# A change to a kernel

A Trainium2 kernel in raw Bass. Each change is traced through the code before it is run; then its result is given, and at the end why.

## The inputs

From the reference program:

~~~python
D_MODEL = 1024
BATCH = 1
SEQ = 256
DEPTH = 1
ATT_Q_HEADS = 8
ATT_KV_HEADS = 2
ATT_HEAD_DIM = 64
WINDOW = 128
ATT_BLOCK = 128
GLA_HEADS = 4
GLA_DK = 64
GLA_DV = 128
GLA_GATE_RANK = 16
GLA_GATE_NORMALIZER = 16.0
GLA_CHUNK = 64
N_EXPERTS = 32
TOP_K = 4
D_EXPERT = 1024
SWIGLU_LIMIT = 7.0
SWIGLU_ALPHA = 1.702
MOE_BLOCK = 128
NORM_EPS = 1e-6
ATT_WIDTH = ATT_Q_HEADS * ATT_HEAD_DIM
ATT_KV_WIDTH = ATT_KV_HEADS * ATT_HEAD_DIM
GLA_K_WIDTH = GLA_HEADS * GLA_DK
GLA_V_WIDTH = GLA_HEADS * GLA_DV
MIX_WIDTH = ATT_WIDTH + GLA_V_WIDTH
IN_SPLITS = (ATT_WIDTH, ATT_KV_WIDTH, ATT_KV_WIDTH, GLA_K_WIDTH, GLA_K_WIDTH, GLA_V_WIDTH, GLA_V_WIDTH, GLA_GATE_RANK)
IN_WIDTH = 2 * ATT_WIDTH + 2 * ATT_KV_WIDTH + 2 * GLA_K_WIDTH + 2 * GLA_V_WIDTH + GLA_GATE_RANK - ATT_WIDTH
HEAD_DIM = 64
NSA_HEADS = 4
NSA_W = NSA_HEADS * HEAD_DIM
NSA_CMP_LEN = 32
NSA_CMP_STRIDE = 16
NSA_CMP_HIDDEN = 256
NSA_SEL_BLOCK = 64
NSA_TOPN = 16
NSA_WINDOW = 512
MOBA_HEADS = 4
BIG = 1e9
def setup_inputs(seed=0):
    out = dict(first_inputs(seed))
    for name, value in second_inputs(seed + 1).items():
        if name != "x":
            out[name + "_2"] = value
    for name, value in third_inputs(seed + 2).items():
        if name != "x":
            out[name + "_3"] = value
    return out
def setup_inputs(seed=0):
    import zlib
    import numpy as np
    out = dict(_drawn_inputs(seed))
    spreads = {}
    factors = {'g_post_mix': 2.821,
     'g_post_ffn': 5.619,
     'sinks': 3.042,
     'b_mlp1': 4.62,
     'b_mlp2': 5.574,
     'c_3': 8.0,
     'w_ada_3': 8.0,
     'b_ada_3': 8.0,
     'norm1_3': 8.0,
     'norm2_3': 8.0,
     'w_in_3': 8.0,
     'w_ret_o_3': 8.0,
     'q_norm_3': 8.0,
     'kv_norm_3': 8.0,
     'w_uq_3': 8.0,
     'w_ukv_3': 8.0,
     'w_mla_o_3': 8.0,
     'w_out_3': 8.0,
     'w_grp_3': 8.0,
     'b_grp_3': 64.0,
     'w_exp_3': 8.0,
     'b_exp_3': 64.0,
     'w1_3': 8.0,
     'w3_3': 8.0,
     'w2_3': 8.0,
     'final_norm_3': 7.933}
    for name, (base, spread) in spreads.items():
        noise = np.random.default_rng([zlib.crc32(name.encode()), seed]).standard_normal(out[name].shape)
        drawn = base * np.exp(spread * noise) if base else spread * noise
        out[name] = __import__('jax').numpy.asarray(drawn.astype(out[name].dtype))
    for name, factor in factors.items():
        out[name] = (out[name] * factor).astype(out[name].dtype)
    return out
~~~

## The kernel

This version passes the check below. Parts that the changes do not touch are left out, as marked.

~~~python
from contextlib import ExitStack
import numpy as np
import concourse.bass as bass
from concourse import mybir
F32 = mybir.dt.float32
ALU = mybir.AluOpType
ACT = mybir.ActivationFunctionType
AX = mybir.AxisListType
P = 128
S = 256
NT = S // P
D = 1024
KT = D // P
E1, F1 = 32, 1024
TOP1 = 4
E3, F3, G3, PG3 = 32, 256, 4, 8
# ... lines 17 to 20 left out
SLOTS = 3
SLAB = 4096
BANK = 512
PBANKS = 3
NEG = -1.0e30
FLOOR = -1.0e20
C1 = 64
# ... lines 28 to 33 stand in the diff
BLK, PART = 16, 4
NBLK, NPART = S // BLK, BLK // PART
STAGES = [
    ("ada1a", [2] * 4, 0), ("rel", [], 1), ("h1T", [], 4), ("in1", [2, 3, 2, 2, 2], 0), ("gate1", [], 1), ("flip", [], 5),
    ("ada1b", [2] * 8, 0), ("mix1T", [], 4), ("out1", [2, 2], 0), ("h2T", [], 4), ("route1", [], 1), ("gates1T", [], 1), ("rank1", [], 1),
# ... lines 39 to 43 left out
    ("mlaT", [], 4), ("mlao", [2, 2], 0), ("mergeT", [], 4), ("out3", [2, 2], 0),
    ("u2T", [], 4), ("route3", [], 1), ("rank3", [], 1),
]
def product_plan():
    first, end, first_slab, release, product, slab = {}, {}, {}, [], 0, 0
    for name, per_slab, extra in STAGES:
        first[name], first_slab[name] = product, slab
# ... lines 51 to 55 left out
        end[name] = product
    return first, end, first_slab, release
def constants():
# ... lines 59 to 77 left out
    before = np.broadcast_to((e[None, :] < e[:, None]).reshape(1, -1), (P, 1024))
# ... lines 79 to 98 left out
def landed_plan():
    at, out = [0] * SLOTS, []
# ... lines 101 to 105 left out
def build(nc, I, out, rel_scratch, dbg=None):
    first, end, first_slab, release = product_plan()
    landed = landed_plan()
    with ExitStack() as ctx:
        def sb(name, shape):
            return ctx.enter_context(nc.sbuf_tensor(name, shape, F32))
        def sem(name):
            return ctx.enter_context(nc.semaphore(name))
        ring = sb("ring", [P, SLOTS, SLAB])
        X = sb("X", [P, NT, D])
        H = sb("H", [P, NT, D])
# ... lines 117 to 128 left out
        ident = sb("ident", [P, P])
# ... lines 130 to 135 left out
        work = ctx.enter_context(nc.sbuf_tensor("work", [P, ROUNDS3 + 1], mybir.dt.int32))
# ... lines 137 to 142 left out
        scr = sb("scr", [P, 13312])
        ps = ctx.enter_context(nc.psum_tensor("ps", [P, 8, BANK], F32))
        def shaped(v, shape):
            names = "abcd"[:len(shape)]
            if len(shape) == 1:
                return v
            return v.rearrange(f"p ({' '.join(names)}) -> p {' '.join(names)}",
                               **{k: s for k, s in zip(names, shape)})
        def carve(base, *shape):
            n = int(np.prod(shape))
            assert base + n <= 13312, (base, shape)
            return shaped(scr[:, base:base + n], shape)
# ... lines 155 to 158 left out
        iota = rows[:, 1792:1792 + C]
# ... lines 160 to 173 left out
        slab_landed = [sem(f"slab_landed{i}") for i in range(SLOTS)]
        product_ready, product_free = sem("product_ready"), sem("product_free")
        consts_landed, first_landed = sem("consts_landed"), sem("first_landed")
        vec_landed = [sem(f"vec_landed{i}") for i in range(GVSLOTS)]
        vec_used = sem("vec_used")
        zeros_ready = sem("zeros_ready")
        rel_stored, rel_landed = sem("rel_stored"), sem("rel_landed")
        moe1_params_landed = sem("moe1_params_landed")
        block2_params_landed, tables_landed, before_landed = sem("block2_params"), sem("tables"), sem("before_landed")
        x_landed, stored = sem("x_landed"), sem("stored")
        dve_step, act_step = sem("dve_step"), sem("act_step")
        var_ready, std_ready = sem("var_ready"), sem("std_ready")
        cond_ready, h1_ready, abs_ready, glog_ready, loglog_ready = (sem(n) for n in (
            "cond_ready", "h1_ready", "abs_ready", "glog_ready", "loglog_ready"))
        mix_ready, h2_ready, route_shift, route_exp, gates_ready = (sem(n) for n in (
            "mix_ready", "h2_ready", "route_shift", "route_exp", "gates_ready"))
        m1 = {n: sem("m1_" + n) for n in (
            "listed", "pick", "pick_back", "gather", "gather_read", "back", "back_read", "up_read", "glu", "sig", "hidden", "turn",
            "turn_read", "down", "down_read", "scatter", "sum", "sum_read", "step")}
# ... lines 193 to 201 stand in the diff
            "y2_ready", "relu_ready", "x2_ready", "u1_ready", "cq_ready", "rope_ready"))
        ret_scores, ret_decayed, ret_out, ret_copied, ret_ready, mlarope_ready = (sem(n) for n in (
            "ret_scores", "ret_decayed", "ret_out", "ret_copied", "ret_ready", "mlarope_ready"))
        ret_gated, merge_ready, u2_ready, final_ready, mla_ready, convsilu_ready = (sem(n) for n in (
            "ret_gated", "merge_ready", "u2_ready", "final_ready", "mla_ready", "convsilu_ready"))
        att = {n: sem("att_" + n) for n in (
            "scores", "scores_read", "shift", "probs", "turned", "turned_copied", "out", "out_read", "sink")}
        lin = {n: sem("lin_" + n) for n in (
# ... lines 210 to 213 left out
        ada_bias, ada_quarters = scr[0:6 * D // P, 6144:6144 + P], carve(6272, P)
# ... lines 215 to 234 left out
        cmp1, cmp2, before = carve(9664, 32, 32), carve(10688, 32, 32), carve(11776, 32, 32)
        SEL, PROD = carve(9216, PASSES, E1), carve(10752, PASSES, E1)
        m1_slabs = [shaped(ring[:, j, :], (KT, BANK)) for j in range(3)] + [
# ... lines 238 to 263 left out
        RV, RG = carve(4096, NT, D), carve(6144, NT, D)
        RTMP = carve(8192, 2, 4, S)
        RT = carve(8192, 4, 2, S)
        CQ, CKV, KPE = carve(10240, NT, 384), carve(11008, NT, S), carve(11520, 2, S)
        CQT, CKVT = carve(12032, 3, S), carve(12800, 2, S)
        MG1, MG2 = carve(0, NT, D), MOD[:, 0:2, :]
        QNT, QPE, KNT, VV = carve(0, 8, S), carve(2048, 2, 4, S), carve(4096, 8, S), carve(9472, NT, D)
# ... lines 271 to 283 stand in the diff
            units.append((kind, tile, group, nk, width))
        for t in range(NT):
            for grp in range(2):
                unit("window", t, grp, P * (t + 1), 64)
# ... lines 288 to 322 left out
        def kpn(ap):
            return ap.rearrange("(k p) n -> p k n", p=P)
        def slot(s, k, n, off=0):
            return shaped(ring[:, s % SLOTS, off:off + k * n], (k, n))
        n_first, n_consts = 4, 28
        @block.sync
        def _(sp):
            at = [0]
            def slab():
                s = at[0]
                at[0] += 1
                if s >= SLOTS:
                    sp.wait_ge(product_ready, release[s - SLOTS])
                return s
            def load(s, dst, src):
                sp.dma_start(dst, src).then_inc(slab_landed[s % SLOTS], 16)
# ... lines 339 to 342 left out
            with nc.allow_non_contiguous_dma("short vectors"):
                for dst, src in ((cvec[:, 0, :], I["c"][0].rearrange("(p k) -> p k", k=KT)),
                                 (cvec[:, 1, :], I["c_3"][0].rearrange("(p k) -> p k", k=KT)),
                                 (ada_bias, I["b_ada"][0].rearrange("(n c) -> n c", c=P)), (ident[:, :], I["c_ident"])):
                    sp.dma_start(dst, src).then_inc(first_landed, 16)
            sp.dma_start(X[:, :, :], I["x"][0].rearrange("(a p) n -> p a n", p=P)).then_inc(x_landed, 16)
# ... lines 349 to 355 left out
            def expert_slab(e, j):
                cols_ = slice(BANK * j, BANK * (j + 1))
                sp.dma_start(b1row[32 * j:32 * j + 1, :], I["b_mlp1"][0][e:e + 1, cols_] if isinstance(e, int)
                             else I["b_mlp1"][0][bass.ds(e, 1), cols_]).then_inc(m1_landed[j], 16)
                sp.dma_start(m1_slabs[j], kpn(I["w_mlp1"][0][e][:, cols_])).then_inc(m1_landed[j], 16)
            sp.wait_ge(product_ready, end["out1"])
            for j in range(3):
                expert_slab(0, j)
            sp.wait_ge(h2_ready, 1)
            expert_slab(0, 3)
            sp.wait_ge(m1["listed"], 1)
            with sp.Fori(1, E1) as e:
                through = sp.value_load(work[0:1, bass.ds(e + (THROUGH - 1), 1)], min_val=1, max_val=PASSES)
                for j in range(4):
                    sp.wait_ge(m1_up[j // 2], through)
                    expert_slab(e, j)
            n_passes = sp.value_load(work[0:1, 0:1], min_val=E1, max_val=PASSES)
            sp.wait_ge(m1_up[1], n_passes)
# ... lines 374 to 392 left out
            for grp in range(2):
                s = slab()
                load(s, slot(s, 3, 768), kpn(I["w_uq_3"][0][:, 768 * grp:768 * (grp + 1)]))
                pe_cols = kpn(I["w_uq_3"][0]).rearrange("p k (h c) -> p k h c", h=8)
                for half in range(2):
                    dst = shaped(ring[:, s % SLOTS, 2304:3072], (3, 4, 64))[:, :, :, 32 * half:32 * half + 32]
# ... lines 399 to 401 left out
            s = slab()
            load(s, slot(s, 2, 2048), kpn(I["w_ukv_3"][0]))
            column_slabs(I["w_mla_o_3"][0], [0, 512, 1024])
            column_slabs(I["w_out_3"][0], [0, 512, 1024])
# ... lines 406 to 424 stand in the diff
        @block.gpsimd
        def _(pool):
            n = [0]
            def const(dst, src):
# ... lines 429 to 477 left out
            pool.dma_start(BIASR, bass.AP(rs.tensor, 0, [[1, P], [BANK, 8], [1, S]])).then_inc(rel_landed, 16)
# ... lines 479 to 486 left out
            pool.dma_start(before, I["c_before"].rearrange("p (a b) -> p a b", a=32)).then_inc(moe1_params_landed, 16)
            vector(4)
            vector(5)
            def expert_slab(e, j):
                pool.dma_start(m1_slabs[j], kpn(I["w_mlp2"][0][e][:, BANK * (j - 4):BANK * (j - 3)])).then_inc(m1_landed[j], 16)
# ... lines 492 to 494 left out
            with pool.Fori(1, E1) as e:
                through = pool.value_load(work[0:1, bass.ds(e + (THROUGH - 1), 1)], min_val=1, max_val=PASSES)
                pool.wait_ge(m1["down"], through)
                for j in (4, 5):
                    expert_slab(e, j)
            pool.wait_ge(m1["sum"], 1)
            pool.dma_start(cw2, I["nsa_cmp_w2_2"][0].rearrange("a (c p) n -> p a c n", p=P)).then_inc(block2_params_landed, 16)
            pool.dma_start(pww, kpn(I["conv_pw_w_2"][0])).then_inc(block2_params_landed, 16)
# ... lines 503 to 514 left out
        def _(pe):
# ... lines 516 to 521 left out
            def close(mm):
                mm.then_inc(product_ready, 1)
                done[0] += 1
            def weights(s):
                pe.wait_ge(slab_landed[s % SLOTS], landed[s])
            def mm_k(o, lhs, rhs, nk, begin=True, end=True):
                for k in range(nk):
                    mm = pe.matmul(o, lhs(k), rhs(k), start=begin and k == 0, stop=end and k == nk - 1)
                return mm
            def turn(src, dst_k=None):
# ... lines 532 to 568 left out
            def modulation(name, j, i):
                at = i - (4 if name == "ada1b" else 0)
# ... lines 571 to 699 left out
            w2 = slot(s + 2, KT, BANK)
# ... lines 701 to 749 left out
            def sum_bank(a, half):
                return ps[:, 4 + 2 * a + half, :]
# ... lines 752 to 755 left out
            def gather(n):
                pe.wait_ge(m1["pick"], n + 1)
                if not (isinstance(n, int) and n == 0):
                    pe.wait_ge(m1["gather_read"], n)
                for k in range(KT):
                    mm = mm_k(ps[:, 3, C1 * k:C1 * (k + 1)], lambda a: H[:, a, P * k:P * (k + 1)], lambda a: PICK[:, a, :], NT)
                mm.then_inc(m1["gather"], 1)
            def back(n):
                pe.wait_ge(m1["pick_back"], n + 1)
                for a in range(NT):
                    mm = pe.transpose(ps[:, 2, S + P * a:S + P * (a + 1)], PICKG[:, a, :, :].rearrange("p t c -> p (t c)"),
                                      ident[:, :])
                mm.then_inc(m1["back"], 1)
            def up(n, b, e):
# ... lines 770 to 786 left out
            def down(n, e):
                pe.wait_ge(m1["turn_read"], 2 * n + 2)
                pe.wait_ge(m1["back_read"], n + 1)
                for j in (4, 5):
                    pe.wait_ge(m1_landed[j], 16 * e + 16)
                for k in range(KT):
                    b, s_, c = k // 4, k // 2 % 2, k % 2
                    for s in range(2):
                        mm = pe.matmul(ps[C1 * s:C1 * (s + 1), 2, :], aT[:, 2 * b + c, C1 * s_:C1 * (s_ + 1)],
                                       m1_slabs[4 + s][:, k, :], start=k == 0, stop=k == KT - 1)
                mm.then_inc(m1["down"], 1)
            def scatter(n, last=False):
                pe.wait_ge(m1["down_read"], n + 1)
                for a in range(NT):
                    for half in range(2):
                        mm = pe.matmul(sum_bank(a, half), GPT[C1 * half:C1 * (half + 1), P * a:P * (a + 1)],
                                       YS[C1 * half:C1 * (half + 1), :], start=False, stop=last, skip_group_check=True)
                mm.then_inc(m1["sum" if last else "scatter"], 1)
# ... lines 805 to 819 left out
            pe.sem_inc(m1["scatter"], 1)
# ... lines 821 to 846 left out
            w1 = slot(s + 1, KT, 396)
# ... lines 848 to 999 left out
            turn(H)
            pe.wait_ge(product_free, end["u2T"])
            tokens(lambda k: wr3[:, k, :], G3 + E3)
            pe.wait_ge(product_free, end["route3"])
            pe.wait_ge(m3["zero"], 1)
            for a in range(NT):
                for half in range(2):
                    pe.matmul(sum_bank(a, half), ones[0:1, 0:P], zero_row, start=True, stop=False, skip_group_check=True)
            b = bank()
            for a in range(NT):
                pe.matmul(b[:, G3 * a:G3 * (a + 1)], tri[:, :], MASK3[:, a, :], start=True, stop=a == 0)
                if a == 1:
                    pe.matmul(b[:, G3:2 * G3], ones[:, 0:P], MASK3[:, 0, :], start=False, stop=True)
# ... lines 1013 to 1065 stand in the diff
            mm.then_inc(m3["sum"], 1)
        @block.scalar
        def _(act):
            done = [0]
            steps = [0]
            roots = [0]
            def step(ins):
                ins.then_inc(act_step, 1)
                steps[0] += 1
                act.wait_ge(act_step, steps[0])
            def product():
                g = done[0]
                act.wait_ge(product_ready, g + 1)
# ... lines 1079 to 1082 left out
            def two(b, n=S):
                return b[:, 0:2 * n].rearrange("p (c n) -> p c n", c=2)
# ... lines 1085 to 1126 left out
            def linear_attention(n, cum, LQb, KDb, LDb, dst, dv):
# ... lines 1128 to 1144 left out
                for a in range(NT):
                    act.activation(dst[:, a, :], ps[:, 4 + a, 0:4 * dv], ACT.Copy).then_inc(lin["read"], 1)
# ... lines 1147 to 1151 left out
            act.activation(csil[:, :, :], cvec[:, :, :], ACT.Silu).then_inc(cond_ready, 1)
# ... lines 1153 to 1197 left out
            def gathered(n):
                if not (isinstance(n, int) and n == 0):
                    act.wait_ge(m1_up[1], n)
                act.wait_ge(m1["gather"], n + 1)
                act.activation(XG, ps[:, 3, :].rearrange("p (k c) -> p k c", k=KT), ACT.Copy).then_inc(m1["gather_read"], 1)
            def way_back(n):
                act.wait_ge(m1["back"], n + 1)
                act.activation(GPT, ps[:, 2, S:2 * S], ACT.Copy).then_inc(m1["back_read"], 1)
            def gate(n, b):
                act.wait_ge(m1["glu"], 2 * n + b + 1)
                act.activation(sig[:, b, :], glu[:, b, :], ACT.Sigmoid, scale=1.702).then_inc(m1["sig"], 1)
            def turned_hidden(n, b):
                act.wait_ge(m1["turn"], 2 * n + b + 1)
                act.activation(aT[:, 2 * b:2 * b + 2, :], two(ps[:, 2 - b, :], P), ACT.Copy).then_inc(m1["turn_read"], 1)
            def outputs(n):
                act.wait_ge(m1["scatter"], n + 1)
                act.wait_ge(m1["down"], n + 1)
                act.activation(YS, ps[:, 2, :], ACT.Copy).then_inc(m1["down_read"], 1)
# ... lines 1216 to 1232 left out
            act.wait_ge(m1["sum"], 1)
            for a in range(NT):
                act.activation(Y[:, a, :].rearrange("p (c n) -> p c n", c=2), ps[:, 4 + 2 * a:6 + 2 * a, :], ACT.Copy)\
                    .then_inc(m1["sum_read"], 1)
# ... lines 1237 to 1270 left out
            act.activation(CTOK[:, :, :], CTOK[:, :, :], ACT.Silu).then_inc(convsilu_ready, 1)
# ... lines 1272 to 1301 left out
            for h in range(4):
                act.wait_ge(ret_out, h + 1)
                act.activation(Y[:, :, S * h:S * (h + 1)], two(ps[:, 6 + h % 2, :]), ACT.Copy).then_inc(ret_copied, 1)
# ... lines 1305 to 1313 left out
            for grp in range(2):
                for j in range(2):
                    read(QNT[:, 4 * grp + 2 * j:4 * grp + 2 * j + 2, :], two(product()))
                for j in range(2):
                    read(QPE[:, j, 2 * grp:2 * grp + 2, :], two(product()))
            for j in range(4):
                read(KNT[:, 2 * j:2 * j + 2, :], two(product()))
# ... lines 1321 to 1325 left out
            wide(H)
            root(2)
            turned()
            read(LR[:, :, :], two(product(), G3 + E3))
            act.wait_ge(route_shift, 2)
# ... lines 1331 to 1355 stand in the diff
                    .then_inc(m3["sum_read"], 1)
            root(2)
        @block.vector
        def _(dve):
# ... lines 1360 to 1362 left out
            def step(ins):
                ins.then_inc(dve_step, 1)
                steps[0] += 1
                dve.wait_ge(dve_step, steps[0])
            def tell(ins, signal, value):
                ins.then_inc(signal, 1)
                dve.wait_ge(signal, value)
# ... lines 1370 to 1394 left out
            def rms_modulate(src, shift, scale, stage, ready, value, mod_stage=None):
# ... lines 1396 to 1399 left out
                for a in range(NT):
                    ins = dve.scalar_tensor_tensor(H[:, a, :], src[:, a, :], rstd[:, a:a + 1], g, ALU.mult, ALU.mult)
# ... lines 1402 to 1409 left out
            def add_gated_norm(src, gate):
# ... lines 1411 to 1414 left out
                for a in range(NT):
                    ins = dve.scalar_tensor_tensor(src[:, a, :], src[:, a, :], rstd[:, a:a + 1], g, ALU.mult, ALU.mult)
# ... lines 1417 to 1437 left out
            def shift(u):
# ... lines 1439 to 1443 left out
                for pair in range(2):
                    ins = dve.scalar_tensor_tensor(
# ... lines 1446 to 1456 left out
            def finish(u):
# ... lines 1458 to 1461 left out
                    step(dve.tensor_tensor(st["sum"], st["sum"], st["sink"], ALU.add))
                else:
                    step(dve.tensor_scalar(st["sum"], st["sum"], 1e-30, None, ALU.max))
# ... lines 1465 to 1470 left out
                at = {"window": 256 * grp, "moba": 256, "mla": 512 * grp}.get(kind, 0)
# ... lines 1472 to 1483 left out
            def linear_attention(n, q, k, cum, LQb, KDb, LDb, AT):
                c4 = cum.rearrange("p c (b i) -> p c b i", i=BLK)
                step(dve.tensor_copy(LQb[:, :, 0, :], c4[:, :, 0, :]))
                for pair in range(2):
                    ins = dve.tensor_tensor(LQb[:, pair, 1:, :], c4[:, pair, 1:, :],
# ... lines 1489 to 1515 left out
                for h in range(2):
                    for pair in range(2):
                        rows_ = slice(64 * h, 64 * h + 64)
# ... lines 1519 to 1521 left out
                for b in range(1, NPART):
                    ins = dve.tensor_tensor(before_part[b - 1], before_part[b - 1], k4[:, :, :, 0:PART * b], ALU.mult)
                    step(ins) if b < NPART - 1 else tell(ins, lin["sub"], n + 1)
                for pair in range(2):
                    step(dve.tensor_tensor(ld4[pair], ld4[pair], later(q, pair), ALU.mult))
                    ins = dve.tensor_tensor(LDb[:, pair], LDb[:, pair], earlier(k, pair), ALU.mult)
# ... lines 1528 to 1531 left out
                for h in range(2):
                    for pair in range(2):
                        rows_ = slice(64 * h, 64 * h + 64)
                        ins = dve.tensor_tensor(QD[rows_, pair, :, h, :], q4[rows_, pair, :, :], LQb[rows_, pair, :, :], ALU.mult)
# ... lines 1536 to 1562 left out
            def log_sigmoid_sums(n, z, part, cum, factor):
                dve.wait_ge(loglog_ready, n)
                for c in range(2):
                    ins = dve.scalar_tensor_tensor(part[:, c, :], z[:, c, :], 0.0, part[:, c, :], ALU.min, ALU.subtract)
# ... lines 1567 to 1578 left out
            def ranks(dst, v, groups, n, c1, c2, order):
                shape = [P, groups, n, n] if groups > 1 else [P, n, n]
                ax = 2 if groups > 1 else 1
                other, own = v.unsqueeze(ax).to_broadcast(shape), v.unsqueeze(ax + 1).to_broadcast(shape)
# ... lines 1583 to 1623 left out
            def pick(n, astep):
                astep(dve.tensor_copy(rcur, RANK[:, :, n]))
                astep(dve.tensor_scalar(PICK[:, 0, :], slots, rcur[:, 0:1], None, ALU.is_equal))
                tell(dve.tensor_scalar(PICK[:, 1, :], slots, rcur[:, 1:2], None, ALU.is_equal), m1["pick"], n + 1)
            def pick_back(n, astep):
                astep(dve.tensor_copy(rcur2, RANK[:, :, n]))
                astep(dve.tensor_copy(gcur, GATE[:, :, n]))
                for a in range(NT):
                    ins = dve.tensor_scalar(PICKG[:, a, :, :], slots.unsqueeze(1).to_broadcast([P, 2, C1]), rcur2[:, a:a + 1],
                                            gcur[:, a:a + 1], ALU.is_equal, ALU.mult)
                    if a == 0:
                        astep(ins)
                tell(ins, m1["pick_back"], n + 1)
# ... lines 1637 to 1670 left out
            def expert_pass(n):
                own = [0]
# ... lines 1673 to 1684 left out
                    tell(dve.tensor_scalar(lin1[:, b, :], ps[:, b, 1:BANK:2], 7.0, -7.0, ALU.min, ALU.max), m1["up_read"],
                         2 * n + b + 1)
# ... lines 1687 to 1700 left out
            for kv in range(2):
                for r in range(2):
                    for jh in range(2):
                        hs = slice(64 * r, 64 * r + 64)
                        ins = dve.tensor_tensor(
# ... lines 1706 to 1715 left out
            for i in range(1, CONVW):
                for c in range(2):
                    ins = dve.scalar_tensor_tensor(CACC[:, c, :], CA[:, c, i:i + S], convw[:, c, i:i + 1], CACC[:, c, :],
# ... lines 1719 to 1744 left out
            dve.sem_inc(y2_ready, 1)
# ... lines 1746 to 1754 left out
            for r in (RQ, RK):
# ... lines 1756 to 1762 left out
                ins = dve.tensor_tensor(x2, x2, RTMP[:, 0], ALU.add)
# ... lines 1764 to 1773 left out
            for a in range(NT):
                step(dve.scalar_tensor_tensor(CQ[:, a, :], CQ[:, a, :], rstd[:, 2 * a:2 * a + 1], qn_row, ALU.mult, ALU.mult))
                ins = dve.scalar_tensor_tensor(CKV[:, a, :], CKV[:, a, :], rstd[:, 2 * a + 1:2 * a + 2], kvn_row, ALU.mult, ALU.mult)
# ... lines 1777 to 1802 left out
            dve.sem_inc(mla_ready, 1)
# ... lines 1804 to 1806 left out
            dve.wait_ge(product_free, end["out3"])
# ... lines 1808 to 1810 left out
            dve.wait_ge(product_free, end["route3"])
# ... lines 1812 to 1836 left out
            def passes(rank, mask, counted, groups, column, ready):
# ... lines 1838 to 1840 left out
                for r in range(ROUNDS):
                    step(dve.tensor_scalar(rank[:, :, groups * r:groups * (r + 1)], r0, -1.0 - C * r, None, ALU.add))
                step(dve.tensor_reduce(moment[:, 0:1], counted[:, NT * groups:(NT + 1) * groups], AX.X, ALU.max))
                step(dve.tensor_scalar(moment[:, 1:2], moment[:, 0:1], float(C), 1.0, ALU.is_gt, ALU.add))
                for r in range(2, ROUNDS):
                    step(dve.tensor_scalar(moment[:, 2:3], moment[:, 0:1], float(C * r), None, ALU.is_gt))
                    step(dve.tensor_tensor(moment[:, 1:2], moment[:, 1:2], moment[:, 2:3], ALU.add))
                step(dve.tensor_copy(work[:, column:column + 1], moment[:, 1:2]))
# ... lines 1849 to 1888 stand in the diff
                moments(X[:, a, :], a)
            inverse_roots(NT, 1e-6, square=True)
            g = vector()
            for a in range(NT):
                ins = dve.scalar_tensor_tensor(H[:, a, :], X[:, a, :], rstd[:, a:a + 1], g, ALU.mult, ALU.mult)
# ... lines 1894 to 1896 left out
            dve.sem_inc(final_ready, 1)
OUT_SHAPE = (1, S, D)
# ... lines 1899 to 1912 left out
~~~

## The check

Each version is built for the chip and then run in the instruction-level simulator with its race detector on. The run must end, and the outputs must be finite and agree with the reference within bounds. A version can fail by a data race, a semaphore race, a deadlock, NaN or inf, wrong values, a read of memory that it has not written, or a refusal by the build. The simulator fills memory that was never written with NaN and refuses most reads of bytes that still belong to an earlier tile.

## Change 1, to the kernel above

~~~diff
--- before.py
+++ after.py
@@ -28,6 +28,10 @@
 PASSES = E1 + TOP1 * S // C1
 C = 96
 ROUNDS = -(-S // C)
+SUBS = C // 32
+JOBS = 4
+TURNS = PG3 * SUBS // JOBS
+GROUP_STEPS = 4
 EXPERT_STEPS = 7
 OF_PASS, THROUGH = 1, 1 + PASSES
 ROUNDS3 = THROUGH + E1
@@ -193,9 +197,9 @@
         m1_up = [sem(f"m1_up{b}") for b in range(2)]
         m1_landed = [sem(f"m1_landed{i}") for i in range(6)]
         m3 = {n: sem("m3_" + n) for n in (
-            "rounds", "pick", "gather", "gather_read", "up", "up_read", "sil", "hidden", "down", "down_read",
-            "scatter", "sum", "sum_read", "zero", "step", "pair_step")}
-        m3_landed = [sem(f"m3_landed{i}") for i in range(SLOTS)]
+            "rounds", "pick", "pick_back", "gather", "gather_read", "gates", "up", "sil", "hidden", "turn", "turn_read",
+            "used", "down", "down_read", "back", "back_read", "scatter", "sum", "sum_read", "zero", "step")}
+        m3_landed = [sem(f"m3_landed{i}") for i in range(6)]
         x1_ready, blocks_ready, conv_ready, convln_ready, keep_ready, log_ready = (sem(n) for n in (
             "x1_ready", "blocks_ready", "conv_ready", "convln_ready", "keep_ready", "log_ready"))
         y2_ready, relu_ready, x2_ready, u1_ready, cq_ready, rope_ready = (sem(n) for n in (
@@ -271,13 +275,17 @@
         YM = carve(0, NT, D)
         LR, GE, LE = carve(0, NT, 36), carve(128, NT, E3), carve(256, NT, G3 + E3)
         cmp3, cmp4 = carve(512, 4, 8, 8), carve(768, 4, 8, 8)
-        XG3, aT3 = carve(5120, KT, C), carve(5888, 2, 2, C)
-        sil3 = carve(6272, 2, 2, C)
-        YA = scr[0:C, 6656:7680]
-        PICK3, RANK3, MASK3 = carve(7680, NT, C), carve(7872, NT, 16), carve(7904, NT, G3)
-        PT3, GS, gcur3, rcur3 = scr[0:C, 7936:8192], scr[0:C, 8192:8224], scr[0:C, 8224:8226], carve(8226, NT)
-        MASKED3 = carve(8232, 3 * G3)
-        zero_row = scr[0:1, 8256:8768]
+        PICKB, RANK3 = carve(1024, NT, C), carve(1216, NT, 16)
+        MASK3, MASKED3 = carve(1248, NT, G3), carve(1256, 3 * G3)
+        rcur3, rcurb = carve(1268, NT), carve(1270, NT)
+        PT3, GSUB, GJOB = scr[0:C, 1280:1536], carve(1536, SUBS, PG3), carve(1560, TURNS)
+        GE3 = carve(1600, NT, (ROUNDS * G3 + 1) * PG3)
+        zero_row = scr[0:1, 1824:2336]
+        XG3, hT3 = carve(5120, KT, C), carve(5888, 2, 4 * C)
+        sil3, aS3 = carve(6656, 2, F3), carve(7168, 2, F3)
+        YS3, PICK3 = scr[0:C, 7680:8704], carve(8704, NT, 2 * C)
+        m3_slabs = [shaped(v.rearrange("p k n -> p (k n)"), (2, KT, F3)) for v in m1_slabs[0:4]] + [
+            shaped(v.rearrange("p k n -> p (k n)"), (4, D)) for v in m1_slabs[4:]]
         before3 = carve(4096, 32, 32)
         units = []
         def unit(kind, tile, group, nk, width):
@@ -406,19 +414,20 @@
             w1 = I["w1_3"][0].rearrange("g e d f -> (g e) d f")
             w3e = I["w3_3"][0].rearrange("g e d f -> (g e) d f")
             w2 = I["w2_3"][0].rearrange("g e f d -> (g e) f d")
-            sp.wait_ge(product_ready, end["out3"])
+            sp.wait_ge(product_ready, end["route3"])
             sp.wait_ge(m3["rounds"], 1)
             n_rounds = sp.value_load(work[0:1, ROUNDS3:ROUNDS3 + 1], min_val=1, max_val=ROUNDS)
             with sp.Fori(0, n_rounds) as r:
-                with sp.Fori(0, E3 // 2) as h:
-                    n = E3 // 2 * r + h
-                    for j in range(2):
-                        sp.wait_ge(m3["up"], 2 * n + j + 1)
-                        sp.dma_start(slot(j, KT, F3), kpn(w1[2 * h + j])).then_inc(m3_landed[j], 16)
-                        sp.dma_start(slot(j, KT, F3, 2048), kpn(w3e[2 * h + j])).then_inc(m3_landed[j], 16)
-                    sp.wait_ge(m3["down"], 4 * n + 1)
-                    sp.dma_start(shaped(ring[:, 2, :], (4, D)),
-                                 w2[bass.ds(2 * h, 2)].rearrange("e (k p) n -> p (e k) n", p=P)).then_inc(m3_landed[2], 16)
+                with sp.Fori(0, E3 // 4) as q:
+                    n = E3 // 4 * r + q
+                    for j in range(4):
+                        sp.wait_ge(m3["up"], SUBS * n + min(j, 2) + 1)
+                        sp.dma_start(m3_slabs[j][:, 0], kpn(w1[4 * q + j])).then_inc(m3_landed[j], 16)
+                        sp.dma_start(m3_slabs[j][:, 1], kpn(w3e[4 * q + j])).then_inc(m3_landed[j], 16)
+                    for j in (4, 5):
+                        sp.wait_ge(m3["used"], 2 * n + j - 3)
+                        sp.dma_start(m3_slabs[j], w2[bass.ds(4 * q + 2 * (j - 4), 2)].rearrange("e (k p) n -> p (e k) n", p=P))\
+                            .then_inc(m3_landed[j], 16)
             sp.wait_ge(final_ready, 1)
             sp.dma_start(out[0].rearrange("(a p) n -> p a n", p=P), H[:, :, :]).then_inc(stored, 16)
             sp.wait_ge(stored, 16)
@@ -1013,53 +1022,100 @@
             for a in range(NT):
                 mm = pe.matmul(b[:, 2 * G3:3 * G3], ones[:, 0:P], MASK3[:, a, :], start=a == 0, stop=a == 1)
             close(mm)
-            pe.sem_inc(m3["up"], 2)
-            pe.sem_inc(m3["down"], 1)
-            pe.sem_inc(m3["scatter"], 1)
+            pe.sem_inc(m3["up"], SUBS)
+            pe.sem_inc(m3["used"], 2)
+            def gather(n):
+                pe.wait_ge(m3["pick"], n + 1)
+                if not (isinstance(n, int) and n == 0):
+                    pe.wait_ge(m3["turn_read"], TURNS * n)
+                for half in range(2):
+                    for k in range(4):
+                        mm = mm_k(ps[:, half, C * k:C * (k + 1)], lambda a: H[:, a, P * (4 * half + k):P * (4 * half + k + 1)],
+                                  lambda a: PICK3[:, a, 0:C], NT)
+                    if half == 0:
+                        for s in range(SUBS):
+                            mm = mm_k(ps[:, 0, 4 * C + PG3 * s:4 * C + PG3 * (s + 1)], lambda a: PICK3[:, a, 32 * s:32 * s + P],
+                                      lambda a: GE3[:, a, bass.ds(PG3 * n, PG3)], NT)
+                    mm.then_inc(m3["gather"], 1)
+            def back(n):
+                pe.wait_ge(m3["pick_back"], n + 1)
+                pe.wait_ge(m3["down_read"], n + 1)
+                for a in range(NT):
+                    mm = pe.transpose(ps[0:C, 2, P * a:P * (a + 1)], PICKB[:, a, :], ident[:, :])
+                mm.then_inc(m3["back"], 1)
+            def scatter(n):
+                pe.wait_ge(m3["back_read"], n + 1)
+                for a in range(NT):
+                    for half in range(2):
+                        mm = pe.matmul(sum_bank(a, half), PT3[:, P * a:P * (a + 1)], YS3[:, BANK * half:BANK * (half + 1)],
+                                       start=False, stop=False, skip_group_check=True)
+                mm.then_inc(m3["scatter"], 1)
+            def jobs(n, i):
+                m = 2 * n + i // SUBS
+                mine = [(JOBS * (i % SUBS) + t) // SUBS for t in range(JOBS)]
+                for j in sorted(set(mine)):
+                    pe.wait_ge(m3_landed[j], 32 * m + 32)
+                if i >= 2:
+                    pe.wait_ge(m3["turn_read"], TURNS * n + i - 1)
+                for k in range(KT):
+                    for t in range(JOBS):
+                        s = (i + t) % SUBS
+                        mm = pe.matmul(ps[32 * t:32 * (t + 1), i % 2, :].rearrange("p (x f) -> p x f", x=2),
+                                       XG3[:, k, 32 * s:32 * (s + 1)], m3_slabs[mine[t]][:, :, k, :], start=k == 0, stop=k == KT - 1)
+                mm.then_inc(m3["up"], 1)
+            def turn_jobs(n, i):
+                pe.wait_ge(m3["hidden"], TURNS * n + i + 1)
+                for c in range(2):
+                    mm = pe.transpose(ps[:, i % 2, P * c:P * (c + 1)], aS3[:, i % 2, P * c:P * (c + 1)], ident[:, :])
+                mm.then_inc(m3["turn"], 1)
+            def down(n, x):
+                m, j = 2 * n + x // 4, 4 + x % 4 // 2
+                pe.wait_ge(m3["turn_read"], TURNS * n + (SUBS * x + SUBS - 1) // JOBS + 1)
+                pe.wait_ge(m3_landed[j], 16 * m + 16)
+                for half in range(2):
+                    for c in range(2):
+                        mm = pe.matmul(ps[0:C, 2 + half, :], hT3[:, c, C * (x % 4):C * (x % 4 + 1)],
+                                       m3_slabs[j][:, 2 * (x % 2) + c, BANK * half:BANK * (half + 1)],
+                                       start=x == 0 and c == 0, stop=x == PG3 - 1 and c == 1)
+                if x % 2:
+                    mm.then_inc(m3["used"], 1)
+            def group_pass(n, first=False):
+                pe.wait_ge(m3["gather_read"], 2 * n + 2)
+                jobs(n, 0)
+                jobs(n, 1)
+                if not first:
+                    back(n - 1)
+                turn_jobs(n, 0)
+                jobs(n, 2)
+                turn_jobs(n, 1)
+                if not first:
+                    scatter(n - 1)
+                down(n, 0)
+                jobs(n, 3)
+                turn_jobs(n, 2)
+                down(n, 1)
+                jobs(n, 4)
+                turn_jobs(n, 3)
+                down(n, 2)
+                down(n, 3)
+                jobs(n, 5)
+                turn_jobs(n, 4)
+                down(n, 4)
+                turn_jobs(n, 5)
+                down(n, 5)
+                gather(n + 1)
+                down(n, 6)
+                down(n, 7)
+                pe.sem_inc(m3["down"], 1)
             pe.wait_ge(m3["rounds"], 1)
-            n_rounds = pe.value_load(work[0:1, ROUNDS3:ROUNDS3 + 1], min_val=1, max_val=ROUNDS)
+            n_groups = G3 * pe.value_load(work[0:1, ROUNDS3:ROUNDS3 + 1], min_val=1, max_val=ROUNDS)
             pe.wait_ge(product_free, end["rank3"])
-            with pe.Fori(0, n_rounds) as r:
-                with pe.Fori(0, G3) as g:
-                    n = G3 * r + g
-                    pe.wait_ge(m3["pick"], n + 1)
-                    pe.wait_ge(m3["down_read"], 16 * n + 2)
-                    pe.wait_ge(m3["up_read"], 8 * n + 2)
-                    for half in range(2):
-                        for k in range(4):
-                            mm = mm_k(ps[:, 2 + half, C * k:C * (k + 1)],
-                                      lambda a: H[:, a, P * (4 * half + k):P * (4 * half + k + 1)],
-                                      lambda a: PICK3[:, a, :], NT)
-                        mm.then_inc(m3["gather"], 1)
-                    for a in range(NT):
-                        pe.transpose(ps[0:C, 0, P * a:P * (a + 1)], PICK3[:, a, :], ident[:, :])
-                    mm_k(ps[0:C, 0, S:S + E3], lambda a: PICK3[:, a, :], lambda a: GE[:, a, :], NT).then_inc(m3["gather"], 1)
-                    with pe.Fori(0, PG3 // 2) as h:
-                        m = PG3 // 2 * n + h
-                        pe.wait_ge(m3["gather_read"], 3 * n + 3)
-                        for j in range(2):
-                            pe.wait_ge(m3_landed[j], 32 * m + 32)
-                            pe.wait_ge(m3["up_read"], 2 * m + j + 1)
-                            for x in range(2):
-                                w = slot(j, KT, F3, 2048 * x)
-                                for c in range(2):
-                                    mm = mm_k(ps[:, j, C * (2 * x + c):C * (2 * x + c + 1)],
-                                              lambda k: w[:, k, P * c:P * (c + 1)], lambda k: XG3[:, k, :], KT)
-                            mm.then_inc(m3["up"], 1)
-                        pe.wait_ge(m3_landed[2], 16 * m + 16)
-                        w = shaped(ring[:, 2, :], (4, D))
-                        for j in range(2):
-                            pe.wait_ge(m3["hidden"], 2 * m + j + 1)
-                            for half in range(2):
-                                pe.wait_ge(m3["down_read"], 4 * m + 2 * j + half + 1)
-                                mm_k(ps[0:C, 2 + half, :], lambda k: aT3[:, j, k, :],
-                                     lambda k: w[:, 2 * j + k, BANK * half:BANK * (half + 1)], 2).then_inc(m3["down"], 1)
-                    pe.wait_ge(m3["down_read"], 16 * n + 18)
-                    for a in range(NT):
-                        for half in range(2):
-                            mm = pe.matmul(sum_bank(a, half), PT3[:, P * a:P * (a + 1)], YA[:, BANK * half:BANK * (half + 1)],
-                                           start=False, stop=False, skip_group_check=True)
-                    mm.then_inc(m3["scatter"], 1)
+            gather(0)
+            group_pass(0, first=True)
+            with pe.Fori(1, n_groups) as n:
+                group_pass(n)
+            back(n_groups - 1)
+            scatter(n_groups - 1)
             for a in range(NT):
                 for half in range(2):
                     mm = pe.matmul(sum_bank(a, half), ones[0:1, 0:P], zero_row, start=False, stop=True, skip_group_check=True)
@@ -1331,25 +1387,44 @@
             act.activation(LE[:, :, :], LE[:, :, :], ACT.Exp).then_inc(route_exp, 1)
             read(MASKED3[:, :], product()[:, 0:3 * G3])
             act.wait_ge(m3["rounds"], 1)
-            n_rounds = act.value_load(work[0:1, ROUNDS3:ROUNDS3 + 1], min_val=1, max_val=ROUNDS)
-            with act.Fori(0, n_rounds) as r:
-                with act.Fori(0, G3) as g:
-                    n = G3 * r + g
-                    for half in range(2):
-                        act.wait_ge(m3["gather"], 3 * n + half + 1)
-                        act.activation(XG3[:, 4 * half:4 * half + 4, :],
-                                       ps[:, 2 + half, 0:4 * C].rearrange("p (k c) -> p k c", k=4), ACT.Copy)\
-                            .then_inc(m3["gather_read"], 1)
-                    act.wait_ge(m3["gather"], 3 * n + 3)
-                    act.activation(PT3, ps[0:C, 0, 0:S], ACT.Copy)
-                    act.activation(GS, ps[0:C, 0, S:S + E3], ACT.Copy).then_inc(m3["gather_read"], 1)
-                    with act.Fori(0, PG3 // 2) as h:
-                        m = PG3 // 2 * n + h
-                        for j in range(2):
-                            act.wait_ge(m3["up"], 2 * m + j + 3)
-                            act.wait_ge(m3["up_read"], 2 * m + j + 1)
-                            act.activation(sil3[:, j, :, :], ps[:, j, 0:2 * C].rearrange("p (c s) -> p c s", c=2), ACT.Silu)\
-                                .then_inc(m3["sil"], 1)
+            n_groups = G3 * act.value_load(work[0:1, ROUNDS3:ROUNDS3 + 1], min_val=1, max_val=ROUNDS)
+            def gathered(n):
+                for half in range(2):
+                    act.wait_ge(m3["gather"], 2 * n + half + 1)
+                    if half == 0:
+                        act.activation(GSUB, ps[:, 0, 4 * C:4 * C + SUBS * PG3].rearrange("p (s e) -> p s e", s=SUBS), ACT.Copy)
+                    act.activation(XG3[:, 4 * half:4 * half + 4, :], ps[:, half, 0:4 * C].rearrange("p (k c) -> p k c", k=4),
+                                   ACT.Copy).then_inc(m3["gather_read"], 1)
+            def gate(n, i):
+                act.wait_ge(m3["up"], TURNS * n + i + 1 + SUBS)
+                act.activation(sil3[:, i % 2, :], ps[:, i % 2, 0:F3], ACT.Silu).then_inc(m3["sil"], 1)
+            def turned_jobs(n, i):
+                act.wait_ge(m3["turn"], TURNS * n + i + 1)
+                at = P * (i % SUBS)
+                act.activation(hT3[:, :, at:at + P], two(ps[:, i % 2, :], P), ACT.Copy).then_inc(m3["turn_read"], 1)
+            def way_back(n):
+                act.wait_ge(m3["back"], n + 1)
+                act.activation(PT3, ps[0:C, 2, 0:S], ACT.Copy).then_inc(m3["back_read"], 1)
+            def group_pass(n, first=False):
+                gate(n, 0)
+                gate(n, 1)
+                if not first:
+                    way_back(n - 1)
+                turned_jobs(n, 0)
+                gate(n, 2)
+                turned_jobs(n, 1)
+                for i in range(3, TURNS):
+                    gate(n, i)
+                    turned_jobs(n, i - 1)
+                turned_jobs(n, TURNS - 1)
+                gathered(n + 1)
+                act.wait_ge(m3["down"], n + 1)
+                act.activation(YS3.rearrange("p (c n) -> p c n", c=2), ps[0:C, 2:4, :], ACT.Copy).then_inc(m3["down_read"], 1)
+            gathered(0)
+            group_pass(0, first=True)
+            with act.Fori(1, n_groups) as n:
+                group_pass(n)
+            way_back(n_groups - 1)
             act.wait_ge(m3["sum"], 1)
             for a in range(NT):
                 act.activation(Y[:, a, :].rearrange("p (c n) -> p c n", c=2), ps[:, 4 + 2 * a:6 + 2 * a, :], ACT.Copy)\
@@ -1849,40 +1924,48 @@
                 dve.sem_inc(ready, 1)
                 return dve.value_load(work[0:1, column:column + 1], min_val=1, max_val=ROUNDS)
             step(dve.memset(zero_row, 0.0))
+            step(dve.memset(GE3, 0.0))
+            for r in range(ROUNDS):
+                step(dve.tensor_copy(GE3[:, :, E3 * r:E3 * (r + 1)], GE[:, :, :]))
             tell(dve.tensor_copy(MASK3[:, :, :], GSEL.rearrange("p (a g) -> p a g", a=NT)), m3["zero"], 1)
             dve.wait_ge(product_free, end["rank3"])
             n_rounds = passes(RANK3[:, :, :], MASK3[:, :, :], MASKED3, G3, ROUNDS3, m3["rounds"])
-            dve.sem_inc(m3["up_read"], 2)
-            dve.sem_inc(m3["down_read"], 2)
-            with dve.Fori(0, n_rounds) as r:
-                with dve.Fori(0, G3) as g:
-                    n = G3 * r + g
-                    dve.tensor_copy(rcur3, RANK3[:, :, n]).then_inc(m3["step"], 1)
-                    dve.wait_ge(m3["step"], 3 * n + 1)
-                    dve.tensor_scalar(PICK3[:, 0, :], iota, rcur3[:, 0:1], None, ALU.is_equal).then_inc(m3["step"], 1)
-                    dve.wait_ge(m3["step"], 3 * n + 2)
-                    tell(dve.tensor_scalar(PICK3[:, 1, :], iota, rcur3[:, 1:2], None, ALU.is_equal), m3["pick"], n + 1)
-                    dve.wait_ge(m3["scatter"], n + 1)
-                    dve.memset(YA, 0.0).then_inc(m3["step"], 1)
-                    with dve.Fori(0, PG3 // 2) as h:
-                        m = PG3 // 2 * n + h
-                        dve.wait_ge(m3["gather_read"], 3 * n + 3)
-                        dve.wait_ge(m3["step"], 3 * n + 3)
-                        dve.tensor_copy(gcur3, GS[:, bass.ds(PG3 * g + 2 * h, 2)]).then_inc(m3["pair_step"], 1)
-                        dve.wait_ge(m3["pair_step"], m + 1)
-                        for j in range(2):
-                            dve.wait_ge(m3["sil"], 2 * m + j + 1)
-                            tell(dve.tensor_tensor(aT3[:, j, :, :], sil3[:, j, :, :],
-                                                   ps[:, j, 2 * C:4 * C].rearrange("p (c s) -> p c s", c=2), ALU.mult),
-                                 m3["hidden"], 2 * m + j + 1)
-                            dve.sem_inc(m3["up_read"], 1)
-                        for j in range(2):
-                            for half in range(2):
-                                i = 4 * m + 2 * j + half
-                                y = YA[:, BANK * half:BANK * (half + 1)]
-                                dve.wait_ge(m3["down"], i + 2)
-                                tell(dve.scalar_tensor_tensor(y, ps[0:C, 2 + half, :], gcur3[:, j:j + 1], y, ALU.mult, ALU.add),
-                                     m3["down_read"], i + 3)
+            n_groups = G3 * n_rounds
+            def group_step(n, i, ins):
+                ins.then_inc(m3["step"], 1)
+                dve.wait_ge(m3["step"], GROUP_STEPS * n + i)
+            def pick(n, done_before):
+                group_step(done_before, 1, dve.tensor_copy(rcur3, RANK3[:, :, n]))
+                for a in range(NT):
+                    ins = dve.tensor_scalar(PICK3[:, a, :].rearrange("p (x c) -> p x c", x=2),
+                                            iota.unsqueeze(1).to_broadcast([P, 2, C]), rcur3[:, a:a + 1], None, ALU.is_equal)
+                    group_step(done_before, 2, ins) if a == 0 else tell(ins, m3["pick"], n + 1)
+            def pick_back(n, done_before):
+                group_step(done_before, 3, dve.tensor_copy(rcurb, RANK3[:, :, n]))
+                for a in range(NT):
+                    ins = dve.tensor_scalar(PICKB[:, a, :], iota, rcurb[:, a:a + 1], None, ALU.is_equal)
+                    group_step(done_before, 4, ins) if a == 0 else tell(ins, m3["pick_back"], n + 1)
+            def group_pass(n, first=False):
+                dve.wait_ge(m3["gather_read"], 2 * n + 1)
+                for t in range(JOBS):
+                    for s in range(SUBS):
+                        rows_, e = slice(32 * t, 32 * (t + 1)), (JOBS * s + t) // SUBS
+                        ins = dve.tensor_copy(GJOB[rows_, s:TURNS:SUBS], GSUB[rows_, s, e:PG3:4])
+                tell(ins, m3["gates"], n + 1)
+                dve.wait_ge(m3["gather"], 2 * n + 2)
+                pick(n + 1, n + 1)
+                for i in range(TURNS):
+                    dve.wait_ge(m3["sil"], TURNS * n + i + 1)
+                    tell(dve.scalar_tensor_tensor(aS3[:, i % 2, :], ps[:, i % 2, F3:2 * F3], GJOB[:, i:i + 1], sil3[:, i % 2, :],
+                                                  ALU.mult, ALU.mult), m3["hidden"], TURNS * n + i + 1)
+                    if i == 1:
+                        if not first:
+                            dve.wait_ge(m3["back"], n)
+                        pick_back(n, n)
+            pick(0, 0)
+            group_pass(0, first=True)
+            with dve.Fori(1, n_groups) as n:
+                group_pass(n)
             dve.wait_ge(m3["sum_read"], NT)
             add_gated(Y, 5)
             for a in range(NT):
~~~

### Trace

1. Hunks in order.
- Constants: SUBS=3, JOBS=4, TURNS=6, GROUP_STEPS=4.
- Semaphores: `m3` gains pick_back, gates, turn, turn_read, used, back and back_read; `up_read` and `pair_step` go. `m3_landed` grows to 6.
- scr layout: PICKB, RANK3, MASK3, GSUB, GJOB, GE3, zero_row, XG3, hT3, sil3, aS3, YS3, PICK3; `m3_slabs` views `m1_slabs`.
- SP: loads quads of experts, paced by `up` and `used`.
- PE: gather, back, scatter, jobs, turn_jobs, down on banks 0 to 3, scatter into banks 4 to 7.
- ACT: gathered, gate, turned_jobs, way_back, YS3 copy.
- DVE: GE3 fill, pick, pick_back, GJOB copies, gated product; `m3["step"]` recounted.

2. Layout. PICKB 1024..1216, RANK3 ..1248, MASK3 ..1256, MASKED3 1256..1268, rcur3 and rcurb ..1272, PT3 1280..1536, GSUB ..1560, GJOB ..1566, GE3 1600..1808, zero_row 1824..2336. Then XG3 5120..5888, hT3 ..6656, sil3 ..7168, aS3 ..7680, YS3 ..8704, PICK3 ..9088. No overlap among these or with before3 at 4096..5120. The places of `m1_slabs[3:6]` are left out, so their overlap with live data cannot be tested.

3. SP pacing of the up slabs. `up` is seeded with 3. Unit 4i+t belongs to expert (4i+t)//3: job 0 uses slabs 0,0,0,1; job 1 uses 1,1,2,2; job 2 uses 2,3,3,3. Quad 1 waits for up ≥ 4, 5, 6, 6, which are jobs 0, 1, 2, 2 of quad 0, the last user of each slab. Quad 0 waits for 1, 2, 3, 3 against seed 3. Two DMAs give 32 per quad and PE waits `32 * m + 32`, the full count. `used` is seeded with 2; down(1) makes it 3 and down(3) makes it 4, matching the quad 1 waits 3 and 4. Closed by `min(j, 2) + 1` and `j - 3`.

4. Do the gates match the rotated subchunks? Job i, tile t reads subchunk (i+t)%3. GSUB for s is built from `PICK3[:, a, 32 * s:32 * s + P]`; partition 32t+q is slot 32(s+t)+q modulo 96. For s=2 the slice ends at 192, the width of PICK3. GJOB columns s and s+3 take experts e and e+4. Job 4, t=3: s=1, e=(4+3)//3=2, plus 4 is expert 6; jobs gives mine=7//3=2 in the second quad. They agree.

5. hT3. Job i lands at 128*(i%3), so unit u sits at 32u and expert e at 96e, which is what `down` reads. down(0) waits for turn_read 1, down(1) for 2, down(3) for 3, down(5) for 5, down(7) for 6. turn_jobs(3) is issued after down(1), so ACT overwriting units 0..3 follows their readers; turn 4 follows down(3). The Trainium skill's TensorE page states that matmuls complete in program order, so the chain holds.

6. PSUM. jobs writes four 32-partition quadrants of one bank; the skill's PSUM page makes the zero region bank × quadrant, so the interleaved `start` flags do not clear each other. Bank i%2 is rewritten by job i+2 after turn_read of turn i (`TURNS * n + i - 1` for the later job). Gather regions in bank 0 end at 408 of 512. The groups close one after another. back(n-1) uses bank 2 after down_read n, and down(n,0) comes after back_read n through scatter.

7. DVE step counts, run by hand. The helper is:
`ins.then_inc(m3["step"], 1)` followed by `dve.wait_ge(m3["step"], GROUP_STEPS * n + i)`.
- `pick(0, 0)`: rcur3 copy, count 1, wait 0+1=1, met. The a=0 tensor_scalar: count 2, wait 2, met. a=1 goes through tell on `pick`, value 1.
- `group_pass(0, first=True)`: waits gather_read ≥ 1, does 12 GJOB copies, tells gates 1, waits gather ≥ 2. All reachable: PE gather(0) needs only pick ≥ 1, and ACT `gathered(0)` follows.
- `pick(n + 1, n + 1)` is then `pick(1, 1)`: `group_step(1, 1, ...)`, count 3, wait 4*1+1 = 5.

8. Is there anything that brings the count from 3 to 5? The other increments of `m3["step"]` are in pick and pick_back, both on DVE. `pick_back(0, 0)` would add two, with waits 3 and 4, but it stands under `if i == 1` in the TURNS loop, after the pick that is blocked. No other engine prints an increment of this semaphore, and the numbering `1, 2` for pick and `3, 4` for pick_back presumes pick_back(n) before pick(n+1). In the code the order is the reverse. DVE therefore stays at the wait with the semaphore at 3.

9. What the others do then. PE runs jobs(0,0) and jobs(0,1), then `turn_jobs(0, 0)` waits hidden ≥ 1, which DVE increments only after the blocked pick. ACT passes gate(0,0) and gate(0,1) and waits turn ≥ 1 in `turned_jobs(0, 0)`. SP loads quad 0, reloads slabs 0 and 1 when up reaches 4 and 5, and waits for up ≥ 6, which needs job 2. All four wait for ever. It does not depend on n_rounds or on timing: the first group always runs.

10. Remaining places. `pe.sem_inc(m3["down"], 1)` follows down(n,7) with no completion wait; the last matmul's increment goes to `used`. The skill's PSUM page says a sequencer-only increment may fire while the matmul is still in flight, so ACT's read of banks 2 and 3 into YS3 may be unordered. It lies after the point where PE stops. The last `pick(n_groups)` could read RANK3 column 12 if n_rounds is 3, while the printed loop of passes writes columns 0..11 only; also later.

11. Would the counts in pick_back alone have been consistent later? They are moot, since DVE does not leave pick(1,1). Buffer reuse of PICKB, aS3 and sil3 is ordered by back, by up after turn, and by turn_read.

12. Weighing. The wait for 5 with 3 increments is certain on every schedule and is met in group 0. The possible race on `down` and the column 12 read come later and are never reached. The forecast is a hang with DVE at `m3["step"]`.

Verdict before the run: it deadlocks (chance of passing: 2 in 100).

### Result

The version deadlocked.

~~~text
DeadlockException: Deadlock detected!
simulate(): machine quiescent with 23 timeline(s) still parked — deadlock:
  core 0 I-4944: parked on SemWait { wait: SyncWait { sync_type: semaphore, id: 169, ant_name: Some("m3_hidden"), wait_mode: sem_ge_imm, wait_value: Some(1), wait_reg: None }, receive_overhead_ns: 29 }
  core 0 I-6446: parked on SemWait { wait: SyncWait { sync_type: semaphore, id: 170, ant_name: Some("m3_turn"), wait_mode: sem_ge_imm, wait_value: Some(1), wait_reg: None }, receive_overhead_ns: 8 }
[cut]
~~~

## Trying a fix

Steps 7 to 9 found it: `m3_hidden` and `m3_turn` wait for 1 because `pick(1, 1)` waits for 5 at 3. Moving pick behind `pick_back(n, n)` restores its numbering. Step 10's `m3["down"]` likely signals early, so PE waits for `used` first.

~~~diff
--- before.py
+++ after.py
@@ -1107,4 +1107,5 @@
                 down(n, 6)
                 down(n, 7)
+                pe.wait_ge(m3["used"], 4 * n + 6)
                 pe.sem_inc(m3["down"], 1)
             pe.wait_ge(m3["rounds"], 1)
@@ -1953,6 +1954,4 @@
                         ins = dve.tensor_copy(GJOB[rows_, s:TURNS:SUBS], GSUB[rows_, s, e:PG3:4])
                 tell(ins, m3["gates"], n + 1)
-                dve.wait_ge(m3["gather"], 2 * n + 2)
-                pick(n + 1, n + 1)
                 for i in range(TURNS):
                     dve.wait_ge(m3["sil"], TURNS * n + i + 1)
@@ -1963,4 +1962,6 @@
                             dve.wait_ge(m3["back"], n)
                         pick_back(n, n)
+                        dve.wait_ge(m3["gather"], 2 * n + 2)
+                        pick(n + 1, n + 1)
             pick(0, 0)
             group_pass(0, first=True)
~~~

Step waits become 1, 2, then 4n+3 and 4n+4 for pick_back and 4n+5 and 4n+6 for pick, each met by its own increment. `used` holds 2 + 4(n+1) after down(n,7), so the added wait ends. The next gather comes after hidden 2 of its group, so no cycle forms. What remains is the unprinted slab placement, values never yet compared, and RANK3 column 12 at three rounds. Chance of passing: 70 in 100.

The patched version passed the check.

The run confirms that the reordered waits end and the values agree; the patched version was not run on a chip. The patch cures the deadlock. It gives up starting pick before the first two gated products. The added PE wait is unproven by itself, since no run had it alone, and it holds the next group's jobs until `down(n, 7)` completes. ACT's wait before the YS3 copy could take `used` instead and spare PE.

## Why change 1 failed

The code decides this: a wait on `m3["step"]` must not ask for more than the increments issued before it on the same in-order vector queue. Before the change each group issued its copy, its first pick and its memset in the order of their waits, 3n+1, 3n+2 and 3n+3, and no pick ran a group ahead. The wait on `m3_step` is not among the printed lines, so its place at the root rests on the code. A chip would hang as well, since nothing else printed raises that semaphore.

The trace in hindsight. The forecast of a hang was right. Steps 7 and 8 decided it, and step 9 named both waits that the message prints.

Step 2 left the places of `m1_slabs[3:6]` open because those lines are left out; the patched version passes with them as they are.

Step 10's doubt about `pe.sem_inc(m3["down"], 1)` was never reached in the failing run. In the patched version PE first waits for `used` at 4n+6, raised by the matmuls of `down` themselves. Whether the old form would fail was not run. The possible read of RANK3 column 12 at three rounds remains through `pick(n + 1, n + 1)`; whether the test reached three rounds is not shown.

To carry over. When a software-pipelined loop moves the next trip's step ahead of this trip's, and both count on one semaphore that the same engine waits on, recount every wait value in issue order through the prologue and the first trip.
